# A change to a kernel

A Trainium2 kernel in raw Bass. Each change is traced through the code before it is run; then its result is given, and at the end why.

## The inputs

From the reference program:

~~~python
D_MODEL = 1024
BATCH = 1
SEQ = 512
DEPTH = 1
D_MIX = D_MODEL
HEAD_DIM = 64
GDN_HEADS = (D_MIX // 2) // HEAD_DIM
GDN_WIDTH = GDN_HEADS * HEAD_DIM
CONV_K = 4
CHUNK = 64
SWA_Q_HEADS = (D_MIX // 2) // HEAD_DIM
SWA_KV_HEADS = 2
SWA_GROUP = SWA_Q_HEADS // SWA_KV_HEADS
SWA_Q_WIDTH = SWA_Q_HEADS * HEAD_DIM
SWA_KV_WIDTH = SWA_KV_HEADS * HEAD_DIM
WINDOW = 128
BLOCK = 128
ROPE_THETA = 10000.0
N_GROUPS = 4
EXPERTS_PER_GROUP = 8
N_EXPERTS = N_GROUPS * EXPERTS_PER_GROUP
TOP_K = 2
D_EXPERT = D_MODEL // 4
EPS = 1e-6
IN_WIDTHS = (GDN_WIDTH, GDN_WIDTH, GDN_WIDTH, GDN_WIDTH, GDN_HEADS, GDN_HEADS,
             SWA_Q_WIDTH, SWA_KV_WIDTH, SWA_KV_WIDTH)
IN_WIDTH = sum(IN_WIDTHS)
MIX_OUT_WIDTH = GDN_WIDTH + SWA_Q_WIDTH
CTX_LEN = 256
GRID_W = 64
MIX_W = 2 * D_MODEL
SSD_HEADDIM = 64
SSD_W = 3 * MIX_W // 4
SSD_HEADS = SSD_W // SSD_HEADDIM
SSD_GROUPS = 4
SSD_HPG = SSD_HEADS // SSD_GROUPS
SSD_STATE = 128
SSD_CONV = 5
SSD_CHUNK = 128
N_EXPERTS_2 = 32
def setup_inputs(seed=0):
    out = dict(first_inputs(seed))
    for name, value in second_inputs(seed + 1).items():
        if name != "x":
            out[name + "_2"] = value
    return out
def setup_inputs(seed=0):
    import zlib
    import numpy as np
    out = dict(_drawn_inputs(seed))
    spreads = {}
    factors = {'b_ada': 3.31,
     'q_norm': 4.955,
     'k_norm': 5.755,
     'sinks': 64.0,
     'b_group': 8.0,
     'b_router': 7.848,
     'ctx_2': 6.586,
     'c_ctx_2': 5.926,
     'b_mod_2': 3.155,
     'norm1_w_2': 4.957,
     'norm2_w_2': 10.822,
     'conv_b_2': 25.744,
     'd_skip_2': 200.0,
     'ssd_norm_w_2': 17.064,
     'pool_scale_2': 3.242,
     'router_b_2': 16.623,
     'b1_2': 25.157,
     'b2_2': 64.0,
     'final_norm_w_2': 23.489}
    for name, (base, spread) in spreads.items():
        noise = np.random.default_rng([zlib.crc32(name.encode()), seed]).standard_normal(out[name].shape)
        drawn = base * np.exp(spread * noise) if base else spread * noise
        out[name] = jnp.asarray(drawn.astype(out[name].dtype))
    for name, factor in factors.items():
        out[name] = (out[name] * factor).astype(out[name].dtype)
    return out
~~~

## The kernel

This version passes the check below. Parts that the changes do not touch are left out, as marked.

~~~python
from contextlib import ExitStack
import numpy as np
import concourse.bass as bass
from concourse import mybir
F32 = mybir.dt.float32
I32 = mybir.dt.int32
ACT = mybir.ActivationFunctionType
ALU = mybir.AluOpType
AX = mybir.AxisListType
P = 128
D = 1024
T = 512
CTX = 256
KT = D // P
NT = T // P
NC_ = CTX // P
EPS = 1e-6
HD = 64
# ... lines 19 to 23 left out
SSD_W = 1536
SSD_H = 24
SSD_G = 4
HPG = SSD_H // SSD_G
ST = 128
XT = SSD_W // P
CONV_T = (SSD_W + 2 * SSD_G * ST) // P
DT_C = 2 * SSD_H
# ... lines 32 to 35 left out
E = 32
# ... lines 37 to 39 left out
TOP2 = 4
LIMIT = 7.0
ALPHA = 1.702
BIG = 1e30
# ... lines 44 to 49 left out
PARAMS = 5
# ... lines 51 to 55 left out
    at, out = 0, {}
# ... lines 57 to 65 left out
        self.fixed, self.kinds, self.order, self.most = fixed, kinds, order, most
# ... lines 67 to 71 left out
        for kind in kinds:
# ... lines 73 to 111 left out
        rank = self.order[b]
# ... lines 113 to 126 left out
        for rank, kind in enumerate(self.kinds):
# ... lines 128 to 163 left out
        at, w = CONST[name]
# ... lines 165 to 192 left out
        for row in range(P // GRID):
# ... lines 194 to 224 left out
        self.row = self.sb("row", [P, ROW_W])
        self.xT = self.sb("xT", [P, KT, T])
        self.hT = self.sb("hT", [P, KT, T])
# ... lines 228 to 234 left out
        self.rn = self.sb("rn", [P, T])
        self.gain = self.sb("gain", [P, 5, KT])
        self.ps = [ctx.enter_context(nc.psum_tensor(f"bank{i}", [P, 512], F32)) for i in range(8)]
# ... lines 238 to 240 left out
        self.zero = self.rn[:, 0:ZERO_W]
# ... lines 242 to 248 left out
    def sb(self, name, shape, dt=F32):
        return self.ctx.enter_context(self.nc.sbuf_tensor(name, shape, dt))
# ... lines 251 to 259 left out
        hT = self.hT[:].rearrange("p k n -> p (k n)")
        parts = [ring[:, i * SEAT:(i + 1) * SEAT] for i in range(8)] + [spare[:, i, :] for i in range(6)]
        return parts + [hT[:, i * SEAT:(i + 1) * SEAT] for i in range(2)]
    def c(self, name, lo=0, hi=None):
        at, w = CONST[name]
        return self.cst[:, at + lo:at + (w if hi is None else hi)]
    def v(self, name, lo=0, hi=None):
        at, w = VEC[name]
        return self.vec[:, at + lo:at + (w if hi is None else hi)]
    def r(self, name, lo=0, hi=None):
        at, w = ROW[name]
        return self.row[:, at + lo:at + (w if hi is None else hi)]
    def plan(self, pieces, slots):
        for src, slot in zip(pieces, slots):
# ... lines 274 to 291 left out
            self.nc.tensor.matmul(self.ps[bank][:, :], self.c("ident"), self.cst[:, 0:512], start=True, stop=True)
    def piece_done(self, i, bank=7):
        one = self.c("one")
        self.nc.tensor.matmul(self.ps[bank][0:1, 511:512], one, one, start=True, stop=True).then_inc(self.used[self.slot[i]], 1)
def bc(ap, n):
    return ap.unsqueeze(2).to_broadcast([ap.shape[0], ap.shape[1], n])
def bm(ap, n):
    return ap.unsqueeze(1).to_broadcast([ap.shape[0], n, ap.shape[1]])
# ... lines 300 to 304 left out
    for kk in range(k0, k1):
# ... lines 306 to 316 left out
        sb = lambda n, s: mem.enter_context(nc.sbuf_tensor(n, s, F32))
        wide = sb("m_wide", [P, KT, 32])
        row = sb("m_row", [P, 2, 512])
# ... lines 320 to 349 left out
                        last = nc.tensor.matmul(k.ps[2][:, i:i + 1], row[:, j % 2, (i % 4) * P:(i % 4 + 1) * P], k.c("one"), start=True, stop=True)
# ... lines 351 to 421 left out
    units = [("conv", m) for m in range(8)] + [("sq", m) for m in range(4)] + [("sk", g) for g in range(SKV)] + \
# ... lines 423 to 430 left out
    tiles = [(t["qkv"][:, m, :], HD ** -0.5 if m < 4 else 1.0) for m in range(8)] + \
# ... lines 432 to 443 left out
        sb = lambda n, s, d=F32: mem.enter_context(nc.sbuf_tensor(f"p1_{n}", s, d))
# ... lines 445 to 486 left out
                    nc.tensor.matmul(k.ps[5 - q][:, :], k.c("ident"), bm(k.c("causal"), 4), start=False, stop=True).then_inc(s["arg"], 1)
# ... lines 488 to 533 left out
                            last = nc.tensor.matmul(k.ps[4][:, c:c + 1], acc[:, j % 2, i * P:(i + 1) * P], k.c("one"), start=True, stop=True)
# ... lines 535 to 550 left out
                        dve.tensor_copy(k.mark[:], k.c("one")).then_inc(k.used[k.slot[at["aux"][j]]], 1)
# ... lines 552 to 607 left out
                    dve.scalar_tensor_tensor(k.hT[:, kk, :], k.xT[:, kk, :], k.gain[:, 0, kk:kk + 1], k.rn[:], ALU.mult, ALU.mult).then_inc(s["scaled"], 1)
# ... lines 609 to 718 left out
def gdn_prepare_phase(k, t):
# ... lines 720 to 724 left out
    with ExitStack() as mem:
        sb = lambda n, s: mem.enter_context(nc.sbuf_tensor(n, s, F32))
# ... lines 727 to 739 left out
        with nc.Block() as block:
# ... lines 741 to 838 left out
                def widen(p, blocks):
                    for w in range(2):
                        to = S(p, w).rearrange("p h (b n) -> p h b n", n=SUB)
                        block_of = k.c("blocks").unsqueeze(1).unsqueeze(3).to_broadcast([P, 4, 8, SUB])
                        dve.tensor_tensor(to, blocks[:, 4 * w:4 * w + 4, :].unsqueeze(2).to_broadcast([P, 4, 8, SUB]), block_of, ALU.mult).then_inc(s["inv"], 1)
# ... lines 844 to 861 left out
            def _(pe):
# ... lines 863 to 872 left out
                    nc.tensor.matmul(k.ps[6][:, :], k.c("ident"), bm(k.c("causal"), 4), start=False, stop=True).then_inc(s["arg"], 1)
# ... lines 874 to 891 left out
                            last = nc.tensor.transpose(k.ps[3 * w + 1][:, h * P:(h + 1) * P], S(p, w)[:, h, :], k.c("ident"))
# ... lines 893 to 940 left out
                flat = t["g"][:].rearrange("p c h -> p (c h)")
# ... lines 942 to 978 left out
        sb = lambda n, s: mem.enter_context(nc.sbuf_tensor(n, s, F32))
# ... lines 980 to 1068 left out
                        last = nc.tensor.transpose(k.ps[5][:, m * P:(m + 1) * P], out[:, c % 2, m * P:(m + 1) * P], k.c("ident"))
# ... lines 1070 to 1114 left out
    units = [(n, hp) for n in range(NT) for hp in range(4)]
    with ExitStack() as mem:
        sb = lambda n, s: mem.enter_context(nc.sbuf_tensor(n, s, F32))
# ... lines 1118 to 1166 left out
                        last = nc.tensor.transpose(k.ps[7][:, m * P:(m + 1) * P], out[:, n % 2, m * P:(m + 1) * P], k.c("ident"))
# ... lines 1168 to 1262 left out
                        last = nc.tensor.matmul(k.ps[4][:, c:c + 1], acc[:, j % 2, i * P:(i + 1) * P], k.c("one"), start=True, stop=True)
# ... lines 1264 to 1325 left out
                        dve.tensor_copy(k.mark[:], k.c("one")).then_inc(k.used[k.slot[mod + u]], 1)
# ... lines 1327 to 1345 left out
def router_phase(k, name, t, w_src, n_logits, top, b_row, hier, stage, plan, gain, shift, seats, up, down, seat_in):
    nc = k.nc
    with ExitStack() as mem:
        sb = lambda n, s, d=F32: mem.enter_context(nc.sbuf_tensor(f"{name}_{n}", s, d))
        wr = sb("wr", [P, KT, n_logits])
        htok = sb("htok", [P, NT, D])
        lg, lm, eq, key = sb("lg", [P, NT, n_logits]), sb("lm", [P, NT, E]), sb("eq", [P, NT, E]), sb("key", [P, NT, E])
        oh = sb("oh", [P, top, NT, E])
        asg, pre = sb("asg", [P, NT, E]), sb("pre", [P, NT, E])
        m, mk = sb("m", [P, top, NT]), sb("mk", [P, NT])
        gl, gm, geq, gk, pg = sb("gl", [P, NT, 4]), sb("gm", [P, NT]), sb("geq", [P, NT, 4]), sb("gk", [P, NT]), sb("pg", [P, NT])
        cnt, over, blk = sb("cnt", [P, E]), sb("over", [P, E]), sb("blk", [P, 8, E])
        num, tot, jump = sb("num", [P, E]), sb("tot", [P, E]), sb("jump", [P, E])
        order, mine, beats, chosen = sb("order", [E, E]), sb("mine", [E, 1]), sb("beats", [E, E]), sb("chosen", [E, PARAMS, E])
        prm, turns = sb("prm", [P, PARAMS, E]), sb("turns", [P, 1])
        far = sb("far", [P, 2, NT, E])
        pos, picked, sl = sb("pos", [P, NT, E]), sb("picked", [P, top, NT, E]), sb("sl", [P, top, NT])
        NA, J = top * NT, plan.splits
        OWN = NA * 3 // 4
        ek, code = sb("ek", [P, top, NT]), sb("code", [P, top, NT])
        whose, what = sb("whose", [P, J]), sb("what", [P, J])
# ... lines 1367 to 1374 stand in the diff
        def place_token(eng, a):
            return eng.tensor_scalar(put[:, a, :], k.c("slot", 0, QUARTER), flat(rest)[:, a:a + 1], flat(code)[:, a:a + 1], ALU.is_equal, ALU.mult)
        with nc.Block() as block:
            @block.sync
            def _(sp):
                sp.dma_start(wr[:], w_src).then_inc(s["w"], 16)
                for i, (kind, b, j) in enumerate(plan.ring_order()[:SEATS]):
                    if i == SEATS - 2:
                        sp.wait_ge(s["tmm"], 2 * NT)
                    src = up[b * plan.ups + j, :, :] if kind == "up" else down[b * plan.downs + j, :, :]
                    sp.dma_start(seats[i], src).then_inc(seat_in[i], 16)
                sp.wait_ge(s["sent"], 16 * NT)
            @block.tensor
            def _(pe):
# ... lines 1389 to 1401 stand in the diff
                        pe.wait_ge(s["tsb"], n - 1)
                    for j in range(4):
                        last = nc.tensor.transpose(k.ps[2 + n % 2][:, j * P:(j + 1) * P], k.hT[:, 4 * half + j, i * P:(i + 1) * P], k.c("ident"))
                    last.then_inc(s["tmm"], 1)
                pe.wait_ge(s["asg"], 1)
# ... lines 1407 to 1409 left out
                nc.tensor.matmul(k.ps[7][0:E, 0:1], pre[:, NT - 1, :], k.c("one"), start=True, stop=False)
                nc.tensor.matmul(k.ps[7][0:E, 0:1], asg[:, NT - 1, :], k.c("one"), start=False, stop=True).then_inc(s["counts"], 1)
                nc.tensor.matmul(k.ps[1][:, 0:NT * E], k.c("lt"), fl(asg), start=True, stop=False)
                nc.tensor.matmul(k.ps[1][:, 0:NT * E], k.c("ones"), fl(pre), start=False, stop=True).then_inc(s["rank"], 1)
                pe.wait_ge(s["beats"], 1)
                nc.tensor.matmul(k.ps[5][0:E, 0:E], k.c("ones", 0, E)[0:E, :], beats[:], start=True, stop=True).then_inc(s["order"], 1)
                pe.wait_ge(s["chosen"], 1)
                nc.tensor.matmul(k.ps[0][:, 0:PARAMS * E], k.c("ones")[0:E, :], chosen[:].rearrange("p a e -> p (a e)"), start=True, stop=True).then_inc(s["params"], 1)
# ... lines 1418 to 1427 left out
            def _(act):
                for kk in range(KT):
# ... lines 1430 to 1436 stand in the diff
                    act.activation(htok[:, i, half * 512:(half + 1) * 512], k.ps[2 + n % 2][:, :], ACT.Copy).then_inc(s["tsb"], 1)
                    if n >= 2 and half == 0:
                        act.wait_ge(s["tsb"], n)
                        act.dma_start(k.a["rows"][(i - 1) * P:i * P, :], htok[:, i - 1, :]).then_inc(s["sent"], 16)
                act.wait_ge(s["tsb"], 2 * NT)
                act.dma_start(k.a["rows"][(NT - 1) * P:NT * P, :], htok[:, NT - 1, :]).then_inc(s["sent"], 16)
                if hier:
                    act.wait_ge(s["gexp_in"], 1)
                    act.activation(gl[:], gl[:], ACT.Exp).then_inc(s["gexp"], 1)
                act.wait_ge(s["exp_in"], 1)
                act.activation(m[:], m[:], ACT.Exp).then_inc(s["exp"], 1)
            @block.vector
            def _(dve):
                def run(i):
                    dve.drain()
                    return i
                def first_max(x, rev, mx, eqt, kt, keyt, n):
                    dve.tensor_reduce(mx, x, AX.X, ALU.max)
                    dve.drain()
                    dve.tensor_tensor(eqt, x, bc(mx, n), ALU.is_equal)
                    dve.drain()
                    dve.tensor_tensor(keyt, eqt, bm(rev, NT), ALU.mult)
                    dve.drain()
                    dve.tensor_reduce(kt, keyt, AX.X, ALU.max)
                    dve.drain()
# ... lines 1462 to 1467 stand in the diff
                if hier:
                    first_max(lg[:, :, 0:4], k.c("rev4"), gm[:], geq[:], gk[:], gl[:], 4)
# ... lines 1470 to 1478 stand in the diff
                else:
                    dve.tensor_copy(lm[:], lg[:])
                dve.drain()
# ... lines 1482 to 1491 stand in the diff
                    last = dve.tensor_tensor(pre[:, i, :], pre[:, i - 1, :], asg[:, i - 1, :], ALU.add)
                    if i == NT - 1:
                        last.then_inc(s["asg"], 1)
                    dve.drain()
                for n in range(top - 1, -1, -1):
                    dve.tensor_tensor(m[:, n, :], m[:, n, :], m[:, 0, :], ALU.subtract) if n else dve.memset(m[:, 0, :], 0.0)
                    dve.drain()
                dve.tensor_copy(zero[:, 0:1], zero[:, 1:2]).then_inc(s["exp_in"], 1)
                dve.wait_ge(s["counts"], 1)
# ... lines 1501 to 1504 left out
                dve.tensor_scalar(beats[:], order[:], mine[:, 0:1], None, ALU.is_lt).then_inc(s["beats"], 1)
                run(dve.tensor_scalar(code[:], ek[:], -float(T), float(E * T), ALU.mult, ALU.add))
                run(dve.tensor_tensor(code[:], code[:], bm(k.c("token"), top), ALU.add))
                dve.wait_ge(s["order"], 1)
                dve.scalar_tensor_tensor(chosen[:], bm(k.ps[5][0:E, 0:E], PARAMS), k.c("token", 0, 1)[0:E, :], bc(params[0:E, :], E), ALU.is_equal, ALU.mult).then_inc(s["chosen"], 1)
                dve.wait_ge(s["exp"], 1)
# ... lines 1511 to 1518 stand in the diff
                rank = k.ps[1][:, 0:NT * E].rearrange("p (i e) -> p i e", i=NT)
                run(dve.tensor_tensor(over[:], cnt[:], total, ALU.subtract))
                dve.wait_ge(s["rank"], 1)
                dve.tensor_tensor(blk[:], bm(over[:], 8), bc(k.c("thresh"), E), ALU.is_gt)
                dve.tensor_tensor(far[:, 0], rank, bm(w0, NT), ALU.is_ge)
                dve.tensor_tensor(far[:, 1], rank, bm(total, NT), ALU.is_ge)
# ... lines 1525 to 1539 left out
                run(dve.tensor_scalar(part[:], part[:], MAGIC, None, ALU.add))
                run(dve.tensor_scalar(part[:], part[:], -MAGIC, None, ALU.add))
                run(dve.scalar_tensor_tensor(rest[:], part[:], -float(QUARTER), sl[:], ALU.mult, ALU.add).then_inc(s["split"], 1))
                for a in range(NA):
                    dve.tensor_scalar(hot[:, a, :], k.c("slot", 0, J), flat(part)[:, a:a + 1], None, ALU.is_equal).then_inc(s["hot"], 1)
                    if a < OWN:
# ... lines 1546 to 1556 stand in the diff
                run(dve.tensor_scalar(whose[:], whose[:], -MAGIC, None, ALU.add))
                dve.scalar_tensor_tensor(what[:], whose[:], -float(T), k.ps[6][:, 0:J], ALU.mult, ALU.add)
                col, split, n = plan.first_col, plan.first_split, plan.count
# ... lines 1560 to 1565 left out
                for g in range(4):
                    rows = slice(g * QUARTER, (g + 1) * QUARTER)
                    dve.tensor_scalar(t["index"][rows, col["N"]:plan.cols], every(what[rows, :], split["N"], 2, many)[:, :, g % 2], 2.0, float(g // 2), ALU.mult, ALU.add)
                    dve.tensor_copy(t["index"][rows, 0:n["W"]], every(what[rows, :], 0, 4, n["W"])[:, :, g])
# ... lines 1570 to 1575 stand in the diff
    k.end()
def expert_phase(k, name, t, up, down, bias, ff, plan, seats, seat_in, b_down=None, shift_gate=None):
    nc = k.nc
    B, U, ND = plan.B, plan.ups, plan.downs
# ... lines 1580 to 1616 left out
    with ExitStack() as mem:
        sb = lambda n, s, d=F32: mem.enter_context(nc.sbuf_tensor(f"{name}_{n}", s, d))
        x, xt = sb("x", [P, 2, D]), sb("xt", [P, D])
        sg = sb("sg", [P, 2, 256])
        av, at = sb("av", [P, ff]), sb("at", [P, FT * P])
# ... lines 1622 to 1660 left out
        with nc.Block() as block:
            @block.sync
            def _(sp):
# ... lines 1664 to 1669 left out
                def weights(kind, e, j):
                    src, per = (up, U) if kind == "up" else (down, ND)
                    return src[bass.ds(e * per + j, 1), :, :].rearrange("a p n -> p (a n)")
                def load_bias(e, slot, parts, p):
                    one, to = bass.ds(e, 1), space("bias", parts, p, bb[slot])[0:P:32, :]
                    if parts[p] == "W":
                        src, to = bias[0][one].rearrange("a c n -> a (c n)").to_broadcast([4, 2 * ff]), to[:, 0:2 * ff]
                    elif parts[p] == "N":
                        src, to = bias[1][one].rearrange("a c n -> (a c) n"), to[:, 0:1024]
                    else:
                        src, to = bias[0][one].rearrange("a c n -> (a c) n"), to[:, 0:512]
# ... lines 1681 to 1731 left out
            def _(pool):
                n = turns(pool)
                def fetch(part, to, slot, index):
                    groups = GROUPS[part]
                    src = k.a["rows"].rearrange("r (g d) -> (r g) d", g=groups)
# ... lines 1737 to 1754 left out
                    pool.tensor_tensor(sign[:, 2:3], k.c("one"), k.c("one"), ALU.mult)
# ... lines 1756 to 1758 left out
            def _(pe):
                k.keep_warm(3, 0)
                n = turns(pe)
                def transpose_x(b, parts, slot):
                    for p, part in enumerate(parts):
                        src = space("x", parts, p, x[:, slot, :])
                        for j in range(8 // GROUPS[part]):
                            last = nc.tensor.transpose(k.ps[x_bank(b, p, j)][:, j % 4 * P:(j % 4 + 1) * P], src[:, j * P:(j + 1) * P], k.c("ident"))
# ... lines 1767 to 1787 left out
                def transpose_a(b, parts, ready):
# ... lines 1789 to 1791 left out
                    for p, part in enumerate(parts):
                        for r in range(ups(part)):
                            pe.wait_ge(s["a_out"], ready(q))
                            q += 1
                            for i in range(tiles_of(part)):
                                f = tiles_of(part) * r + i
                                src = space("av", parts, p, av)[:, f * P:(f + 1) * P]
                                last = nc.tensor.transpose(k.ps[a_bank(b, p, f)][:, f % 4 * P:(f % 4 + 1) * P], src, k.c("ident"))
# ... lines 1800 to 1847 left out
                            last = nc.tensor.transpose(k.ps[2][0:E, i * P:(i + 1) * P], t["mass"][:, i, :], k.c("ident"))
# ... lines 1849 to 1972 left out
                    dve.tensor_copy(k.mark[:], k.c("one"))
# ... lines 1974 to 2054 left out
                        dve.tensor_copy(sign[:, 0:1], k.c("one")).then_inc(s["freed"], 1)
# ... lines 2056 to 2058 left out
                            dve.tensor_copy(sign[:, 1:2], k.c("one")).then_inc(s["freed"], 1)
# ... lines 2060 to 2075 left out
                    dve.tensor_copy(sign[:, 0:1], k.c("one")).then_inc(s["freed"], 1)
# ... lines 2077 to 2079 left out
                    dve.tensor_copy(sign[:, 1:2], k.c("one")).then_inc(s["freed"], 1)
# ... lines 2081 to 2085 left out
def combine_phase(k, name, t, top, gate, keep, out=None):
    nc = k.nc
    units = [(i, n) for i in range(NT) for n in range(top)]
    SEATS = len(units)
    with ExitStack() as mem:
        sb = lambda n, s, d=F32: mem.enter_context(nc.sbuf_tensor(f"{name}_{n}", s, d))
# ... lines 2092 to 2162 left out
                    dve.scalar_tensor_tensor(acc[:, i % 2, :], seat(u), t["wts"][:, n, i:i + 1], acc[:, i % 2, :], ALU.mult, ALU.add).then_inc(s_added, 1)
# ... lines 2164 to 2188 left out
                            last = nc.tensor.transpose(k.ps[2 * (i % 2) + half][:, j * P:(j + 1) * P], acc[:, i % 2, kk * P:(kk + 1) * P], k.c("ident"))
# ... lines 2190 to 2196 left out
def project2_phase(k, t, hc, cx, first, gain, gain_c):
# ... lines 2198 to 2200 left out
    units = [("x", m) for m in range(LAG)]
# ... lines 2202 to 2205 left out
    bank = lambda kind, m: k.ps[m % 3] if kind == "x" else k.ps[3 + m % 2]
    depth = {"x": 3, "c": 2}
    last_of = {("x" if q == CONV_T // 4 - 1 else "c", 4 * q + 3): q for q in range(CONV_T // 4)}
    with ExitStack() as mem:
# ... lines 2210 to 2216 stand in the diff
            def _(sp):
                sp.dma_start(cx, k.a["ctxT"]).then_inc(s["cx"], 16)
                sp.dma_start(k.a["spill_x"], k.xT[:]).then_inc(s["spill"], 16)
# ... lines 2220 to 2222 left out
            def _(pe):
                def context_sums():
                    pe.wait_ge(s["cadd"], 1)
                    nc.tensor.matmul(k.ps[6][:, 0:CTX], k.c("ones"), hc[:, 0, :], start=True, stop=True).then_inc(s["css"], 1)
                def dt_rows():
# ... lines 2228 to 2235 stand in the diff
                    if u == len(units) - 1:
                        dt_rows()
                    if m >= depth[kind]:
# ... lines 2239 to 2242 left out
                    src = k.hT if kind == "x" else hc
                    for kk in range(KT):
                        if u == 0:
                            pe.wait_ge(s["h"], kk + 1)
                        if kind == "c" and m == 0:
                            pe.wait_ge(s["hc"], kk + 1)
                        last = nc.tensor.matmul(bank(kind, m)[:, 0:n], w[:, kk, c0:c0 + P], src[:, kk, :], start=kk == 0, stop=kk == KT - 1)
                    last.then_inc(s["mm"], 1)
                    if (kind, m) in last_of:
                        k.piece_done(first + last_of[kind, m])
                    if u == 1:
# ... lines 2254 to 2261 stand in the diff
                def convolve(u, kind, m):
                    n = T if kind == "x" else CTX
                    cv = (cvx if kind == "x" else cvc)[:, m % 2, :]
# ... lines 2265 to 2277 left out
                for kk in range(KT):
                    dve.scalar_tensor_tensor(k.hT[:, kk, :], k.xT[:, kk, :], gain(kk), k.rn[:], ALU.mult, ALU.mult).then_inc(s["scaled"], 1)
# ... lines 2280 to 2284 left out
                for u, (kind, m) in enumerate(units):
                    convolve(u, kind, m)
                    if u == 0:
                        dve.wait_ge(s["crt"], 1)
                        dve.reciprocal(rc[:], rc[:])
                        dve.drain()
                        for kk in range(KT):
                            dve.scalar_tensor_tensor(hc[:, kk, :], cx[:, kk, :], gain_c(kk), rc[:], ALU.mult, ALU.mult).then_inc(s["cscaled"], 1)
                dve.wait_ge(s["dt"], 1)
                dve.tensor_copy(t["dt"][:].rearrange("p i c -> p (i c)"), k.ps[7][:, 0:(NT + NC_) * DT_C])
            @block.scalar
            def _(act):
                for kk in range(KT):
                    act.wait_ge(s["scaled"], kk + 1)
                    act.activation(k.hT[:, kk, :], k.hT[:, kk, :], ACT.Identity, bias=k.mod2[:, kk, 0:1]).then_inc(s["h"], 1)
                act.wait_ge(s["cx"], 16)
                for kk in range(KT):
                    act.activation(hc[:, kk, :], cx[:, kk, :], ACT.Square).then_inc(s["csq"], 1)
                act.wait_ge(s["css"], 1)
                act.activation(rc[:], k.ps[6][:, 0:CTX], ACT.Sqrt, scale=1.0 / D, bias=k.c("eps")).then_inc(s["crt"], 1)
                for kk in range(KT):
                    act.wait_ge(s["cscaled"], kk + 1)
                    act.activation(hc[:, kk, :], hc[:, kk, :], ACT.Identity, bias=k.mod2[:, kk, 1:2]).then_inc(s["hc"], 1)
                act.wait_ge(s["spill"], 16)
                for u, (kind, m) in enumerate(units):
# ... lines 2310 to 2316 stand in the diff
                        dst = t["mix"][:, m, :] if m < XT else t["bc"][:, m - XT, :]
                        last = act.activation(dst, cvx[:, m % 2, :], ACT.Silu, bias=b)
# ... lines 2319 to 2322 left out
def ssd_prepare_phase(k, t):
    nc = k.nc
    NTT = NT + NC_
    W = NTT * DT_C
    with ExitStack() as mem:
        sb = lambda n, s, d=F32: mem.enter_context(nc.sbuf_tensor(f"q_{n}", s, d))
# ... lines 2329 to 2338 left out
        xw = ring[:, 8192:8192 + 4 * SSD_W].rearrange("p (n c) -> p n c", n=4)
# ... lines 2340 to 2343 left out
        with nc.Block() as block:
# ... lines 2345 to 2349 left out
            def _(act):
# ... lines 2351 to 2362 left out
                for d, b in ((0, 0), (1, 1)):
                    src = k.ps[b][:, 0:W].rearrange("p (i d h) -> p i d h", i=NTT, d=2)[:, :, d, :]
# ... lines 2365 to 2400 left out
            def _(pe):
                def turn(n):
# ... lines 2403 to 2408 left out
                    for q in range(4):
                        m = 4 * j + q
                        if kind == "c":
                            src = t["xc"][:, m, i * P:(i + 1) * P]
                        else:
                            src = (t["mix"][:, m, :] if m < XT else t["bc"][:, m - XT, :])[:, i * P:(i + 1) * P]
# ... lines 2415 to 2428 left out
                for n in range(2 * SSD_G):
# ... lines 2430 to 2436 left out
                    last.then_inc(s["smm"], 1)
                pe.wait_ge(s["tsb"], len(jobs) - BY_DVE)
                k.keep_warm(1, 7)
    k.end()
def ssd_scan_phase(k, t, first):
    nc = k.nc
    TF = k.hT[:].rearrange("p k n -> p (k n)")
    TX = k.xT[:].rearrange("p k n -> p (k n)")
    R6 = lambda ap: ap.rearrange("p (h n) -> p h n", h=HPG)
    R3 = lambda ap: ap.rearrange("p (m n) -> p m n", m=3)
    TS, TR = k.ring[:, 0, :], k.ring[:, 1, :]
    gf, gb = (R6(TF[:, 0:768]), R6(TF[:, 768:1536])), (R6(TR[:, 0:768]), R6(TR[:, 768:1536]))
    ew = (R6(TF[:, 1536:2304]), R6(TX[:, 2048:2816]))
    wf, wb = (R6(TF[:, 2304:3072]), R6(TX[:, 2816:3584])), (R6(TR[:, 1536:2304]), R6(TR[:, 2304:3072]))
    xd = tuple(ap.rearrange("p (d n) -> p d n", d=2) for ap in (TF[:, 3072:3840], TS[:, 3072:3840]))
    eg = (R3(TR[:, 3072:3456]), R3(TX[:, 3584:3968]))
# ... lines 2453 to 2459 stand in the diff
    NF = len(fwd)
    SPLIT = 4
    heads = lambda g: slice(g * HPG, (g + 1) * HPG)
# ... lines 2463 to 2469 stand in the diff
        @block.sync
        def _(sp):
            k.send_pieces(sp, first + 2)
            sp.wait_ge(s["pmm"], NF)
            sp.wait_ge(s["ymm"], NF)
            sp.dma_start(k.hT[:], k.a["spill_h"]).then_inc(s["h"], 16)
            sp.wait_ge(s["h"], 16)
        @block.gpsimd
        def _(pool):
            def dosed(u):
                _, c, g = units[u]
                if u >= 2:
                    pool.wait_ge(s["ymm"], u - 1)
                for d in range(2):
                    hs = slice(d * SSD_H + g * HPG, d * SSD_H + (g + 1) * HPG)
# ... lines 2485 to 2509 left out
        def _(pe):
            def decay_sums(u):
# ... lines 2512 to 2516 left out
                for half in range(2):
                    hs = slice(3 * half, 3 * half + 3)
                    nc.tensor.matmul(k.ps[half][:, 0:384], k.c("gt"), gf[u % 2][:, hs, :].rearrange("p h n -> p (h n)"), start=True, stop=False)
                pe.wait_ge(s["gb"], u + 1)
                pe.wait_ge(s["gb_pool"], u + 1)
                for half in range(2):
                    hs = slice(3 * half, 3 * half + 3)
                    nc.tensor.matmul(k.ps[half][:, 0:384], k.c("lt"), gb[u % 2][:, hs, :].rearrange("p h n -> p (h n)"), start=False, stop=True)
                if u >= 1:
                    pe.wait_ge(s["cb"], u)
                nc.tensor.matmul(k.ps[2][:, 0:P], t["bc"][:, g, tok], t["bc"][:, SSD_G + g, tok], start=True, stop=True).then_inc(s["pmm"], 1)
            def state_part(u):
                kind, c, g = units[u]
                d = 0 if kind == "f" else 1
                C = t["bc"][:, SSD_G + g, c * P:(c + 1) * P]
                sums, part = off_banks(u)
                if u == NF + 1:
                    pe.wait_ge(s["e"], NF)
                elif u >= 1:
# ... lines 2536 to 2544 stand in the diff
                    last = nc.tensor.matmul(part[:, m * P:(m + 1) * P], state(d, g)[:, m * P:(m + 1) * P], C, start=True, stop=True)
                last.then_inc(s["omm"], 1)
            def inside_products(u):
                if u >= 1:
                    pe.wait_ge(s["y"], u)
                pe.wait_ge(s["xd"], u + 1)
                pe.wait_ge(s["wf"], u + 1)
                pe.wait_ge(s["wb"], u + 1)
# ... lines 2553 to 2557 left out
                last.then_inc(s["ymm"], 1)
# ... lines 2559 to 2576 left out
        def _(act):
            def masks(u):
                _, c, g = units[u]
                if u >= 2:
                    act.wait_ge(s["pmm"], u - 1)
                for d, (to, mask, made) in enumerate(((gf, "le", "gf"), (gb, "ge", "gb"))):
                    for h in range(HPG if d == 0 else SPLIT):
                        hh = d * SSD_H + g * HPG + h
                        last = act.activation(to[u % 2][:, h, :], k.c(mask), ACT.Copy, scale=t["a"][:, c, hh:hh + 1])
                    last.then_inc(s[made], 1)
            def decays(u):
                act.wait_ge(s["pmm"], u + 1)
                if u >= 2:
                    act.wait_ge(s["wb"], u - 1)
# ... lines 2591 to 2610 stand in the diff
                act.activation(eg[u % 2], R3(off_banks(u)[0][:, 0:384]), ACT.Exp).then_inc(s["eg"], 1)
                if u + 1 < NF:
                    decays(u + 1)
# ... lines 2614 to 2616 left out
        def _(dve):
            def inside(u):
                _, c, g = units[u]
                y = t["mix"][:, 3 * g:3 * g + 3, c * P:(c + 1) * P]
                dve.wait_ge(s["ymm"], u + 1)
                dve.tensor_tensor(y, y, R3(k.ps[3][:, 0:384]), ALU.add).then_inc(s["y"], 1)
            def weights(u):
                dve.wait_ge(s["pmm"], u + 1)
# ... lines 2625 to 2743 left out
def two_blocks(nc, a, stop=None):
    ctx = ExitStack()
    with ctx:
# ... lines 2747 to 2771 left out
        wts = k.sb("wts", [P, TOP2, NT])
# ... lines 2773 to 2775 left out
            def sb(n, s, d=F32):
                t[n] = mem.enter_context(nc.sbuf_tensor(f"t_{n}", s, d))
# ... lines 2778 to 2823 left out
        with ExitStack() as mem:
            def sb(n, s, d=F32):
                t[n] = mem.enter_context(nc.sbuf_tensor(f"u_{n}", s, d))
            sb("mix", [P, MIXT, T])
            with ExitStack() as mem1:
# ... lines 2829 to 2831 left out
                xt_b = mem1.enter_context(nc.sbuf_tensor("u_xb", [P, 8192], F32))
                t["xtok"] = xt_b[:, 0:NT * SSD_W].rearrange("p (i c) -> p i c", i=NT)
                t["btok"] = xt_b[:, NT * SSD_W:8192].rearrange("p (i c) -> p i c", i=NT)
                hc = xt_b[:, 0:KT * CTX].rearrange("p (k n) -> p k n", k=KT)
# ... lines 2836 to 2865 left out
def lay_out(x):
# ... lines 2867 to 2877 left out
    row = dict(a_log=i["a_log"], dt_bias=i["dt_bias"], g_out=i["gdn_out_norm"], sinks=i["sinks"],
# ... lines 2879 to 2924 left out
~~~

## The check

Each version is built for the chip and then run in the instruction-level simulator with its race detector on. The run must end, and the outputs must be finite and agree with the reference within bounds. A version can fail by a data race, a semaphore race, a deadlock, NaN or inf, wrong values, a read of memory that it has not written, or a refusal by the build. The simulator fills memory that was never written with NaN and refuses most reads of bytes that still belong to an earlier tile.

## Change 1, to the kernel above

~~~diff
--- before.py
+++ after.py
@@ -1367,8 +1367,9 @@
         part, rest = sb("part", [P, top, NT]), sb("rest", [P, top, NT])
         hot, put = sb("hot", [P, NA, J]), sb("put", [P, NA, QUARTER])
         flat = lambda ap: ap[:].rearrange("p n i -> p (n i)")
-        zero, lt = sb("zero", [P, E]), sb("lt", [n_logits, T])
-        names = ("scaled", "h", "w", "ltmm", "lt", "lmm", "tmm", "tsb", "row", "gexp_in", "gexp", "exp_in", "exp", "asg", "counts", "rank", "beats", "order", "chosen", "params",
+        zero, lt = sb("zero", [P, E]), sb("lt", [HD + n_logits, T])
+        fold = blk[:].rearrange("p j e -> p (j e)")[:, 0:n_logits]
+        names = ("scaled", "h", "w", "ltmm", "pad", "lt", "lt_odd", "lmm", "wts", "mass", "tmm", "tsb", "row", "gexp_in", "gexp", "exp_in", "exp", "asg", "counts", "rank", "beats", "order", "chosen", "params",
                  "split", "hot", "put", "map", "sent")
         s = {n: k.sem(f"{name}_{n}") for n in names}
         lead, leadc, params = k.c(f"lead{stage}"), k.c(f"leadc{stage}"), k.c(f"params{stage}")
@@ -1389,13 +1390,15 @@
                 pe.wait_ge(s["w"], 16)
                 for kk in range(KT):
                     pe.wait_ge(s["h"], kk + 1)
-                    last = nc.tensor.matmul(k.ps[5][0:n_logits, :], wr[:, kk, :], k.hT[:, kk, :], start=kk == 0, stop=kk == KT - 1)
+                    o = HD * (kk % 2)
+                    last = nc.tensor.matmul(k.ps[5][o:o + n_logits, :], wr[:, kk, :], k.hT[:, kk, :], start=kk < 2, stop=kk >= KT - 2)
                 last.then_inc(s["ltmm"], 1)
                 for n in range(2 * NT):
                     if n == 1:
                         pe.wait_ge(s["lt"], 1)
+                        pe.wait_ge(s["lt_odd"], 1)
                         for i in range(NT):
-                            last = nc.tensor.transpose(k.ps[0][:, i * 64:i * 64 + n_logits], lt[:, i * P:(i + 1) * P], k.c("ident", 0, n_logits)[0:n_logits, :])
+                            last = nc.tensor.matmul(k.ps[0][:, i * 64:i * 64 + n_logits], lt[:, i * P:(i + 1) * P], fold[0:HD + n_logits, :], start=True, stop=True)
                         last.then_inc(s["lmm"], 1)
                     i, half = divmod(n, 2)
                     if n >= 2:
@@ -1430,7 +1433,8 @@
                     act.wait_ge(s["scaled"], kk + 1)
                     act.activation(k.hT[:, kk, :], k.hT[:, kk, :], ACT.Identity, bias=shift(kk)).then_inc(s["h"], 1)
                 act.wait_ge(s["ltmm"], 1)
-                act.activation(lt[:], k.ps[5][0:n_logits, :], ACT.Copy).then_inc(s["lt"], 1)
+                act.wait_ge(s["pad"], 1)
+                act.activation(lt[0:n_logits, :], k.ps[5][0:n_logits, :], ACT.Copy).then_inc(s["lt"], 1)
                 for n in range(2 * NT):
                     i, half = divmod(n, 2)
                     act.wait_ge(s["tmm"], n + 1)
@@ -1462,6 +1466,10 @@
                 for kk in range(KT):
                     dve.scalar_tensor_tensor(k.hT[:, kk, :], k.xT[:, kk, :], gain(kk), k.rn[:], ALU.mult, ALU.mult).then_inc(s["scaled"], 1)
                 dve.memset(zero[:], 0.0)
+                dve.memset(lt[32:HD, :], 0.0).then_inc(s["pad"], 1)
+                dve.tensor_tensor(fold, k.c("ident", 0, n_logits), k.c("ident", HD, HD + n_logits), ALU.add)
+                dve.wait_ge(s["ltmm"], 1)
+                dve.tensor_copy(lt[HD:HD + n_logits, :], k.ps[5][HD:HD + n_logits, :]).then_inc(s["lt_odd"], 1)
                 dve.wait_ge(s["lmm"], 1)
                 lgp = k.ps[0][:, 0:256].rearrange("p (i n) -> p i n", i=NT)[:, :, 0:n_logits]
                 run(dve.tensor_tensor(lg[:], lgp, bm(b_row, NT), ALU.add))
@@ -1470,9 +1478,6 @@
                     dve.tensor_tensor(geq[:], gl[:], bc(gk[:], 4), ALU.is_equal)
                     dve.drain()
                     run(dve.tensor_tensor(gl[:], lg[:, :, 0:4], bc(gm[:], 4), ALU.subtract).then_inc(s["gexp_in"], 1))
-                    dve.wait_ge(s["gexp"], 1)
-                    run(dve.tensor_reduce(pg[:], gl[:], AX.X, ALU.add))
-                    run(dve.reciprocal(pg[:], pg[:]))
                     run(dve.tensor_scalar(geq[:], geq[:], BIG, -BIG, ALU.mult, ALU.add))
                     for gi in range(4):
                         dve.tensor_tensor(lm[:, :, 8 * gi:8 * gi + 8], lg[:, :, 4 + 8 * gi:12 + 8 * gi], bc(geq[:, :, gi], 8), ALU.add)
@@ -1482,10 +1487,12 @@
                 for n in range(top):
                     first_max(lm[:], k.c("rev"), m[:, n, :], eq[:], ek[:, n, :], key[:], E)
                     run(dve.tensor_tensor(oh[:, n], key[:], bc(ek[:, n, :], E), ALU.is_equal))
-                    run(dve.scalar_tensor_tensor(lm[:], oh[:, n], -3.0 * BIG, lm[:], ALU.mult, ALU.add))
-                run(dve.tensor_tensor(asg[:], oh[:, 0], oh[:, 1], ALU.add))
-                for n in range(2, top):
-                    run(dve.tensor_tensor(asg[:], asg[:], oh[:, n], ALU.add))
+                    if n + 1 < top or top > 2:
+                        run(dve.scalar_tensor_tensor(lm[:], oh[:, n], -3.0 * BIG, lm[:], ALU.mult, ALU.add))
+                if top > 2:
+                    run(dve.tensor_scalar(asg[:], lm[:], -2.0 * BIG, None, ALU.is_lt))
+                else:
+                    run(dve.tensor_tensor(asg[:], oh[:, 0], oh[:, 1], ALU.add))
                 dve.memset(pre[:, 0, :], 0.0)
                 dve.drain()
                 for i in range(1, NT):
@@ -1511,8 +1518,11 @@
                 run(dve.tensor_reduce(mk[:], m[:].rearrange("p n i -> p i n"), AX.X, ALU.add))
                 run(dve.reciprocal(mk[:], mk[:]))
                 if hier:
+                    dve.wait_ge(s["gexp"], 1)
+                    run(dve.tensor_reduce(pg[:], gl[:], AX.X, ALU.add))
+                    run(dve.reciprocal(pg[:], pg[:]))
                     run(dve.tensor_tensor(mk[:], mk[:], pg[:], ALU.mult))
-                dve.tensor_tensor(t["wts"][:, 0:top, :], m[:], bm(mk[:], top), ALU.mult)
+                dve.tensor_tensor(t["wts"][:, 0:top, :], m[:], bm(mk[:], top), ALU.mult).then_inc(s["wts"], 1)
                 dve.wait_ge(s["params"], 1)
                 run(dve.tensor_copy(prm[:].rearrange("p a e -> p (a e)"), k.ps[0][:, 0:PARAMS * E]))
                 w0, total, start, jump1, rest_of = (prm[:, i, :] for i in range(PARAMS))
@@ -1546,11 +1556,6 @@
                         place_token(dve, a).then_inc(s["hot"], 1)
                 dve.tensor_copy(t["slots"][:, 0:top, :], sl[:])
                 dve.tensor_copy(t["table"][:, COLS:COLS + 1], turns[:])
-                if top == TOP2:
-                    run(dve.tensor_tensor(t["mass"][:], oh[:, 0], bc(t["wts"][:, 0, :], E), ALU.mult))
-                    for n in range(1, top):
-                        run(dve.tensor_tensor(key[:], oh[:, n], bc(t["wts"][:, n, :], E), ALU.mult))
-                        run(dve.tensor_tensor(t["mass"][:], t["mass"][:], key[:], ALU.add))
                 dve.wait_ge(s["map"], 1)
                 run(dve.tensor_scalar(whose[:], k.ps[6][:, 0:J], -(T - 1) / 2.0, 1.0 / T, ALU.add, ALU.mult))
                 run(dve.tensor_scalar(whose[:], whose[:], MAGIC, None, ALU.add))
@@ -1570,6 +1575,18 @@
                 dve.tensor_scalar(t["index"][:, col["Q"]:col["Q"] + n["Q"]], what[:, split["Q"]:split["Q"] + n["Q"]], 4.0, k.c("quarter"), ALU.mult, ALU.add)
             @block.gpsimd
             def _(pool):
+                pool.wait_ge(s["wts"], 1)
+                if top == TOP2:
+                    pool.tensor_tensor(t["mass"][:], oh[:, 0], bc(t["wts"][:, 0, :], E), ALU.mult)
+                    pool.tensor_tensor(key[:], oh[:, 1], bc(t["wts"][:, 1, :], E), ALU.mult).then_inc(s["mass"], 1)
+                    pool.tensor_tensor(eq[:], oh[:, 2], bc(t["wts"][:, 2, :], E), ALU.mult)
+                    pool.wait_ge(s["mass"], 1)
+                    pool.tensor_tensor(t["mass"][:], t["mass"][:], key[:], ALU.add).then_inc(s["mass"], 1)
+                    pool.wait_ge(s["mass"], 2)
+                    pool.tensor_tensor(key[:], oh[:, 3], bc(t["wts"][:, 3, :], E), ALU.mult).then_inc(s["mass"], 1)
+                    pool.tensor_tensor(t["mass"][:], t["mass"][:], eq[:], ALU.add).then_inc(s["mass"], 1)
+                    pool.wait_ge(s["mass"], 4)
+                    pool.tensor_tensor(t["mass"][:], t["mass"][:], key[:], ALU.add)
                 pool.wait_ge(s["split"], 1)
                 for a in range(OWN, NA):
                     place_token(pool, a).then_inc(s["put"], 1)
@@ -2210,7 +2227,7 @@
         sb = lambda n, s: mem.enter_context(nc.sbuf_tensor(f"p2_{n}", s, F32))
         cvx, cvc, rc = sb("cvx", [P, 2, T]), sb("cvc", [P, 2, CTX]), sb("rc", [P, CTX])
         names = ("cx", "spill", "scaled", "h", "csq", "cadd", "css", "crt", "cscaled", "hc", "mm", "conv", "silu", "dtmm", "dtsb", "dt")
-        dt_x, dt_c = k.rn[0:DT_C, :], rc[0:DT_C, :]
+        dt_x, dt_c = k.rn[0:DT_C, :], rc[HD:HD + DT_C, :]
         s = {n: k.sem(f"p2_{n}") for n in names}
         with nc.Block() as block:
             @block.sync
@@ -2228,8 +2245,7 @@
                     w = k.piece(pe, first + 5)
                     for kk in range(KT):
                         nc.tensor.matmul(k.ps[6][0:DT_C, :], w[:, kk, :], k.hT[:, kk, :], start=kk == 0, stop=kk == KT - 1)
-                    for kk in range(KT):
-                        last = nc.tensor.matmul(k.ps[5][0:DT_C, 0:CTX], w[:, kk, :], hc[:, kk, :], start=kk == 0, stop=kk == KT - 1)
+                        last = nc.tensor.matmul(k.ps[5][HD:HD + DT_C, 0:CTX], w[:, kk, :], hc[:, kk, :], start=kk == 0, stop=kk == KT - 1)
                     last.then_inc(s["dtmm"], 1)
                     k.piece_done(first + 5)
                 for u, (kind, m) in enumerate(units):
@@ -2254,8 +2270,10 @@
                         context_sums()
                 pe.wait_ge(s["dtsb"], 1)
                 for i in range(NT + NC_):
+                    o = 0 if i < NT else HD
+                    eye = k.c("ident", o, o + DT_C)[o:o + DT_C, :]
                     src = dt_x[:, i * P:(i + 1) * P] if i < NT else dt_c[:, (i - NT) * P:(i - NT + 1) * P]
-                    last = nc.tensor.matmul(k.ps[7][:, i * DT_C:(i + 1) * DT_C], src, k.c("ident")[0:DT_C, 0:DT_C], start=True, stop=True)
+                    last = nc.tensor.matmul(k.ps[7][:, i * DT_C:(i + 1) * DT_C], src, eye, start=True, stop=True)
                 last.then_inc(s["dt"], 1)
             @block.vector
             def _(dve):
@@ -2310,7 +2328,7 @@
                     if u == len(units) - 1:
                         act.wait_ge(s["dtmm"], 1)
                         act.activation(dt_x, k.ps[6][0:DT_C, :], ACT.Copy)
-                        act.activation(dt_c, k.ps[5][0:DT_C, 0:CTX], ACT.Copy).then_inc(s["dtsb"], 1)
+                        act.activation(dt_c, k.ps[5][HD:HD + DT_C, 0:CTX], ACT.Copy).then_inc(s["dtsb"], 1)
                     act.wait_ge(s["conv"], u + 1)
                     b = k.v("convb2", m, m + 1)
                     if kind == "x":
@@ -2453,7 +2471,6 @@
     cbf, cbb = (TX[:, 1536:1664], TX[:, 3968:4096]), (TR[:, 3456:3584], TR[:, 3584:3712])
     xw = TX[:, 0:SSD_W]
     tmp = R3(TX[:, 1664:2048])
-    wide = (k.rn[:, 0:384], TR[:, 3712:4096])
     fwd = [("f", c, g) for c in range(NT) for g in range(SSD_G)]
     bwd = [("b", c, g) for c in reversed(range(NT)) for g in range(SSD_G)]
     units = fwd + bwd
@@ -2463,7 +2480,7 @@
     by_head = lambda ap: ap.rearrange("p (h e) -> p h e", e=HD)
     state = lambda d, g: t["state"][:, d, g * 384:(g + 1) * 384]
     off_banks = lambda u: (k.ps[0], k.ps[1]) if u >= NF and u % 2 else (k.ps[4], k.ps[5])
-    names = ("gf", "gb", "gb_pool", "pmm", "e", "cb", "wf", "wb", "ymm", "omm", "eg", "y", "off", "xd", "xw", "aged", "smm", "ssb", "wide", "h")
+    names = ("gf", "gb", "gb_pool", "pmm", "e", "cb", "wf", "wb", "ymm", "omm", "eg", "y", "off", "xd", "xw", "aged", "smm", "ssb", "h")
     s = {n: k.sem(f"r_{n}") for n in names}
     assert k.slot[first] == 2
     with nc.Block() as block:
@@ -2536,9 +2553,10 @@
                     back = u if u <= NF else u - 1
                     pe.wait_ge(s["eg"], back)
                     pe.wait_ge(s["off"], back)
-                pe.wait_ge(s["wide"], u + 1)
                 for m in range(3):
-                    nc.tensor.matmul(sums[:, m * P:(m + 1) * P], wide[u % 2][:, m * P:(m + 1) * P], k.c("le" if d == 0 else "ge"), start=True, stop=True)
+                    for o in range(2):
+                        h = d * SSD_H + g * HPG + 2 * m + o
+                        nc.tensor.matmul(sums[o * HD:(o + 1) * HD, m * P:(m + 1) * P], t["a"][:, c, h:h + 1].to_broadcast([P, HD]), k.c("le" if d == 0 else "ge"), start=True, stop=True)
                 if u >= SSD_G:
                     pe.wait_ge(s["ssb"], u - SSD_G + 1)
                 for m in range(3):
@@ -2591,20 +2609,10 @@
                 for half in range(2):
                     last = act.activation(ew[u % 2][:, 3 * half:3 * half + 3, :], k.ps[half][:, 0:384].rearrange("p (h n) -> p h n", h=3), ACT.Exp)
                 last.then_inc(s["e"], 1)
-            def widen(u):
-                kind, c, g = units[u]
-                d = 0 if kind == "f" else 1
-                if u >= 2:
-                    act.wait_ge(s["omm"], u - 1)
-                hs = slice(d * SSD_H + g * HPG, d * SSD_H + (g + 1) * HPG)
-                act.activation(by_head(wide[u % 2]), bc(t["a"][:, c, hs], HD), ACT.Copy).then_inc(s["wide"], 1)
             masks(0)
-            widen(0)
             masks(1)
             decays(0)
             for u, (kind, c, g) in enumerate(units):
-                if u + 1 < len(units):
-                    widen(u + 1)
                 act.wait_ge(s["omm"], u + 1)
                 if u >= 2:
                     act.wait_ge(s["off"], u - 1)
~~~

### Trace

1. Hunks in diff order.
 - Router memory: `lt` grows to `[HD + n_logits, T]`, `fold` views `blk`, and semaphores `pad`, `lt_odd`, `wts`, `mass` are new.
 - Router PE: even kk go to ps[5] rows from 0, odd kk to rows from 64; the four transposes become matmuls against `fold`.
 - Router ACT: waits `pad`, copies only `lt[0:n_logits]`.
 - Router DVE: zeroes `lt[32:64]`, builds `fold`, copies the odd half.
 - `pg` moves below; `asg` comes from `lm` when top > 2; the last mask is conditional.
 - `wts` is signalled; `mass` moves to GpSimd using `key` and `eq`.
 - project2: `dt_c` moves to `rc[64:112]`, ps[5] output to rows 64:112, and the identity slice follows.
 - Scan: `wide` and its semaphore go; `sums` is made by six 64-column matmuls from `t["a"]`.

2. Are the split logits complete? n_logits is 32, or 36 when hierarchical (4 + 32). kk = 0 has o = 0, start True; kk = 1 has o = 64, start True; kk = 4 accumulates at 0; kk = 6 and 7 stop. The two starts clear different quadrants (0 or 0-1, and 2 or 2-3), and the Trainium skill's PSUM page says the clear covers only the quadrants written. Rows 64:100 fit below 128. Neither half erases the other.

3. Is every row read by the fold matmul written? For 36: ACT writes 0:36, memset writes 32:64, DVE writes 64:100, and the matmul reads 0:100. For 32: 0:32, 32:64, 64:96, read 0:96. The overlap 32:36 is ordered by `act.wait_ge(s["pad"], 1)`, so zeros cannot land over logits. The partition windows 32:64 and 64:100 start at quadrant boundaries.

4. Does `fold` hold the right matrix? Row r, column j is ident[r,j] + ident[r,64+j], which is one at r = j and r = 64+j. The product is lt[j] + lt[64+j], the full sum. Its width 36 fits the 256 columns of `blk`. DVE issues `fold` before the copy that raises `lt_odd`, and PE waits on `lt_odd`; the DVE queue is strict FIFO, with a wait on `ltmm` between. `blk` is overwritten only after DVE waited `lmm` and `rank`. That use is closed in both directions.

5. Do ACT and DVE collide on ps[5] after `ltmm`? ACT reads rows 0:36, quadrants 0 and 1; DVE reads 64:100, quadrants 2 and 3. The PSUM page measures different quadrants of one bank as clean. The later order matmul in ps[5] follows PE's waits on `lt` and `lt_odd`. No deadlock arises: DVE issues all eight scaled ops and `pad` before it waits `ltmm`, and ACT produces every `h` before it waits.

6. Does delaying `pg` expose `gl`? DVE subtracts into `gl` and raises `gexp_in`; ACT exponentiates in place, then `gexp`. The printed lines between do not touch `gl`, and DVE waits `gexp` before the reduction. Each reduction and reciprocal is drained, and `mk` is multiplied afterwards.

7. Is `asg` equal to the former sum? With top = 4, masks are applied for n = 0, 1, 2, 3; a chosen lane is about -3e30, below -2e30. An unchosen lane is a plain logit, or -1e30 under group masking, above the threshold. Four distinct lanes give one each. With top = 2 the mask runs for n = 0 only, and `lm` has no printed later reader. The values match.

8. Do the GpSimd operations race? Ops: mass = p0; key = p1 (+1); eq = p2; wait 1; mass += key (+1, now 2); wait 2; key = p3 (3); mass += eq (4); wait 4; mass += key. The third sum reads key and mass after both increments. Key is overwritten only after its reader finished at value 2, and eq was issued before that reader. Only op 2 can satisfy wait 1, since the next increment is issued later. DVE's last printed use of `eq` and `key` precedes `wts`; lines 1525-1539 are left out. All operands are SBUF, legal for GpSimd. For top = 2 only the `wts` wait remains, and DVE raises it in both cases.

9. project2: does the interleaved loop disturb a group? ps[6][0:48] and ps[5][64:112] are separate banks; each gets start at kk = 0 and stop at 7. The final increment follows all sixteen matmuls. By the last unit all `hc` waits have run in the first c unit. ACT copies partitions 64:112 to 64:112. DVE's earlier reads of `rc` ended before `hc` was made, so the overwrite is ordered.

10. Do the return transposes line up? For i = 0, 3: K rows 0:48, identity [0:48, 0:48], ps[7] columns 0:48 and 144:192. For i = 4, 5: rows 64:112, identity [64:112, 64:112], columns 192:240 and 240:288. The arithmetic is right. But could i = 3 and i = 4 run as different row tiles into bank 7? A K of 48 at partition 64 must occupy the upper row half, and the PSUM page says different row tiles of one tiling mode may not write one bank × quadrant together. No wait separates them. Whether K = 48 at partition 0 is placed in a 64-row mode, and whether the check models this PE-to-PE collision, is not printed. The byte ranges are disjoint and one queue issues them, so this remains a possible B rather than a shown one.

11. Scan values: formerly columns m*128 + o*64 held head 2m+o broadcast 64 times. Now h = d*24 + g*6 + 2m + o, for example u = 0 gives 0..5, and u = 31 (b, c = 0, g = 3) gives 42..47. Output rows o*64 onward receive the same sums. Three m times two o fill 128 × 384 before ACT reads it. Each is a single start/stop product, so clearing bits harms no neighbour. The stationary stride-0 pattern varies only in the free dimension.

12. Did the `wide` wait protect a bank? u = 1 still waits eg and off at 1. For u = 16, back is 16. u = 17 takes ps[0]/ps[1] and waits `e` at 16, the last decay read. u = 18 waits 17, covering u = 16 in ps[4]/ps[5]; u = 19 waits 18, covering 17. `t["a"]` is already read by `masks` in this phase and is not written in printed lines. Bank reuse stays guarded.

13. Space growth is small: `lt` is 2 KiB per partition either way. Semaphores rise by four per router and fall by one in the scan; the pool's accounting is left out.

14. The forecast is a pass. The riskiest new access is the ps[7] write from partitions 64:112 beside that from 0:48: disjoint columns and single-queue issue close the byte overlap, while row-tile concurrency keeps B as the main residual. The refusal of the broadcast stationary operand is a smaller one.

Verdict before the run: it passes the check (chance of passing: 66 in 100).

### Result

The version failed with a data race.

~~~text
PsumBankConflict: PSUM bank conflict (core 0): PE WRITE(bank7) and the earlier PE WRITE(bank7) both use PSUM bank 7, partitions 0-31, and nothing orders them: the earlier instruction is PE instruction #2898 and engine PE is only synchronized with PE instructions through #2884. PSUM collision: two Tensor Engine matmuls from different row tiles (stationary operands at SBUF partitions 0 and 64, tiling mode 64x128) write the same PSUM bank quadrant (partitions 0-127 and 0-127) without ordering. The PE array runs different row tiles of one tiling mode concurrently; on trn2 this is NRT error 1004 (PSUM_COLLISION) at 4 or more fp32 columns per matmul and silently wrong sums at 1-2 columns.
Prior Instruction I-8239 :  PE Matmult out=[dt.float32@bank7_set+144:[[512, 128], [1, 48]]] in=[dt.float32@cst_set:[[3385, 48], [1, 48]], dt.float32@rn_set+384:[[512, 48], [1, 128]]] start_tensor_calc=True stop_tensor_calc=True tile_size=(64, 128) tile_position=(0, 0) 
Current Instruction I-8240 :  PE Matmult out=[dt.float32@bank7_set+192:[[512, 128], [1, 48]]] in=[dt.float32@cst_set+216704:[[3385, 48], [1, 48]], dt.float32@p2_rc_set+16384:[[256, 48], [1, 128]]] start_tensor_calc=True stop_tensor_calc=True tile_size=(64, 128) tile_position=(64, 0) 
~~~

## Trying a fix

Step 10 found it: I-8239 is i = 3 (bank7 column 144, `dt_x`, partition 0), and I-8240 is i = 4 (column 192, `dt_c`, partition 64). Both run in mode 64x128. A completion wait between them keeps one bank and one copy; no other printed product repeats this.

~~~diff
--- before.py
+++ after.py
@@ -2275,4 +2275,7 @@
                     src = dt_x[:, i * P:(i + 1) * P] if i < NT else dt_c[:, (i - NT) * P:(i - NT + 1) * P]
                     last = nc.tensor.matmul(k.ps[7][:, i * DT_C:(i + 1) * DT_C], src, eye, start=True, stop=True)
+                    if i == NT - 1:
+                        last.then_inc(s["dt"], 1)
+                        pe.wait_ge(s["dt"], 1)
                 last.then_inc(s["dt"], 1)
             @block.vector
@@ -2309,5 +2312,5 @@
                         for kk in range(KT):
                             dve.scalar_tensor_tensor(hc[:, kk, :], cx[:, kk, :], gain_c(kk), rc[:], ALU.mult, ALU.mult).then_inc(s["cscaled"], 1)
-                dve.wait_ge(s["dt"], 1)
+                dve.wait_ge(s["dt"], 2)
                 dve.tensor_copy(t["dt"][:].rearrange("p i c -> p (i c)"), k.ps[7][:, 0:(NT + NC_) * DT_C])
             @block.scalar
~~~

PE raises `dt` on i = 3 and waits for it before i = 4, so the two row tiles no longer overlap. The second increment is ordered after that wait, and DVE now waits for both before it reads bank 7. A left-out waiter on `dt` is unlikely. The main risk is a fault not yet reached: the second router's GpSimd use of `key` and `eq` beside left-out DVE lines, or the scan's broadcast stationary operand. A pass is likelier than not. Chance of passing: 80 in 100.

The patched version passed the check.

The run confirms that one completion wait between i = 3 and i = 4 ends the conflict and that DVE's count of 2 is reached; the patched version was not run on a chip. The patch cures the fault and keeps all of the change. That no left-out line waits on `dt` was a guess. The GpSimd and scan hunks were not tested alone.

## Why change 1 failed

The deciding rule is in the Trainium skill's PSUM page and in the message: different row tiles of one tiling mode may not write one bank × quadrant at the same time, and software has to order them. Before the change `dt_c` was `rc[0:DT_C, :]`, so all six products started at partition 0 in one row tile, for which queue order is enough. A chip would be harmed: the page measures error 1004 at 4 or more fp32 columns per matmul, and these have 48.

The trace in hindsight. Step 10 found the exact pair and then left it as "a possible B rather than a shown one". Step 14 set it aside: "disjoint columns and single-queue issue close the byte overlap". Byte overlap was never the test; bank and quadrant are. The code printed the start partitions 0 and 64, K = 48 for both, the common bank 7, 128 output partitions, and no wait in the loop. For K = 48 at partition 64 to fit the array, it has to be a 64-row tile. That was enough to forecast the data race; the open point about the tiling mode of the product at partition 0 deserved weight as likely, not as a residual.

Step 2's matmuls use all 128 rows and split only output columns, so they do not share this fault. Neither do the scan's, for the same reason. Step 8's statement that eq "was issued before that reader" gives the issue alone; what lies between eq's write and its read is GpSimd's wait for value 2, on that reader's increment. The patched version kept both parts and passed.

To carry over. When a change moves the operands of some matmuls with K of 64 or less to another start partition, check whether they and their neighbours in the queue of the same tiling mode write the same PSUM bank and quadrant with no wait between; disjoint columns and one PE queue do not order different row tiles of one tiling mode.
